# A change to a kernel

A Trainium2 kernel in raw Bass. Each change is traced through the code before it is run; then its result is given, and at the end why.

## The inputs

From the reference program:

~~~python
D_MODEL = 1024
BATCH = 1
SEQ = 512
DEPTH = 2
GRID_W = 64
CTX_LEN = 256
EPS = 1e-6
FOURIER_HEADS = 4
FOURIER_HEAD_DIM = D_MODEL // 8
FOURIER_WIDTH = FOURIER_HEADS * FOURIER_HEAD_DIM
HEAD_DIM = 64
N_Q_HEADS = (D_MODEL // 2) // HEAD_DIM
N_KV_HEADS = 2
GQA_GROUP = N_Q_HEADS // N_KV_HEADS
ATTN_WIDTH = N_Q_HEADS * HEAD_DIM
KV_WIDTH = N_KV_HEADS * HEAD_DIM
Q_END = FOURIER_WIDTH + ATTN_WIDTH
IN_WIDTH = Q_END + 2 * KV_WIDTH
MIX_WIDTH = FOURIER_WIDTH + ATTN_WIDTH
WINDOW = 128
BLOCK = 128
ROPE_THETA = 10000.0
POOL_WINDOWS = (2, 4, 8, 16)
POOL_GROUP = D_MODEL // len(POOL_WINDOWS)
FFN_HIDDEN = ((-(-8 * D_MODEL // 3)) + 255) // 256 * 256
N_EVEN = (DEPTH + 1) // 2
N_ODD = DEPTH // 2
DEPTH_2 = 1
MEM_LEN = 256
NSA_HEADS = 8
NSA_KV_HEADS = 2
NSA_GROUP = NSA_HEADS // NSA_KV_HEADS
SB_HEADS = 8
MIX_WIDTH_2 = (NSA_HEADS + SB_HEADS) * HEAD_DIM
CMP_LEN = 32
CMP_STRIDE = 16
CMP_HIDDEN = 256
SEL_BLOCK = 64
SEL_TOPK = 16
WINDOW_2 = 512
Q_BLOCK = 128
def setup_inputs(seed=0):
    out = dict(first_inputs(seed))
    for name, value in second_inputs(seed + 1).items():
        if name != "x":
            out[name + "_2"] = value
    return out
def setup_inputs(seed=0):
    import zlib
    import numpy as np
    out = dict(_drawn_inputs(seed))
    spreads = {}
    factors = {'ctx': 3.263,
     'norm_mix_g': 3.261,
     'attn_sink': 64.0,
     'nsa_q_norm_2': 8.0,
     'nsa_kc_norm_2': 8.0,
     'nsa_ks_norm_2': 8.0,
     'nsa_kw_norm_2': 8.0,
     'cmp_pos_k_2': 8.0,
     'cmp_pos_v_2': 3.285,
     'mem_x_norm_2': 8.0,
     'mem_kv_norm_2': 8.0,
     'mem_q_norm_2': 8.0,
     'mem_k_norm_2': 8.0,
     'ffn2_norm_2': 3.237}
    for name, (base, spread) in spreads.items():
        noise = np.random.default_rng([zlib.crc32(name.encode()), seed]).standard_normal(out[name].shape)
        drawn = base * np.exp(spread * noise) if base else spread * noise
        out[name] = __import__('jax').numpy.asarray(drawn.astype(out[name].dtype))
    for name, factor in factors.items():
        out[name] = (out[name] * factor).astype(out[name].dtype)
    return out
~~~

## The kernel

This version passes the check below. Parts that the changes do not touch are left out, as marked.

~~~python
from contextlib import ExitStack
import numpy as np
import concourse.bass as bass
from concourse import mybir
ALU = mybir.AluOpType
ACT = mybir.ActivationFunctionType
AXX = mybir.AxisListType.X
F32 = mybir.dt.float32
F32R = mybir.dt.float32r
BF16 = mybir.dt.bfloat16
I32 = mybir.dt.int32
P = 128
T = 512
# ... lines 14 to 19 left out
SLOT = 2048
NEG = -1e30
EPS = 1e-6
# ... lines 23 to 31 left out
CST = {"ident": 0, "ones": 128, "bd": 256, "eps": 384, "one": 385, "freq": 386, "valid": 387, "zero": 388, "half": 389, "pick": 390, "sign1": 394, "sign2": 396}
NCST = 398
# ... lines 34 to 50 left out
    def up(self, *keys):
        return self._raise(1, keys)
# ... lines 53 to 58 left out
        self.kind, self.src, self.tag = kind, src, tag
# ... lines 60 to 65 left out
        src = A["ada_w"][layer, k * 256:(k + 1) * 256, j * 1024:(j + 1) * 1024]
# ... lines 67 to 120 left out
def program(nc, A, out, tables):
    ctx = ExitStack()
    with ctx:
        def signal(name):
            return Signal(ctx.enter_context(nc.semaphore(name)), tables.setdefault(name, {}))
        MM, ST, SC, PT, AO = (signal(n) for n in ("pe_product", "pe_statistic", "pe_scores", "pe_turned", "pe_attended"))
        WHI, AX, AE, EX, AF = (signal(n) for n in ("act_weight_hi", "act_split", "act_copied", "act_exp", "act_function"))
        WLO, VX, VE, VS, VA, VF = (signal(n) for n in ("dve_weight_lo", "dve_split", "dve_copied", "dve_softmax",
                                                       "dve_modulation", "dve_result"))
# ... lines 130 to 136 left out
        def sb(name, shape, dt=F32, stack=ctx):
            return stack.enter_context(nc.sbuf_tensor(name, shape, dt))
# ... lines 139 to 141 left out
        pb = [ps[:, i * 512:(i + 1) * 512] for i in range(8)]
# ... lines 143 to 147 left out
        raw = [sbr(f"raw{i}", [P, SLOT]) for i in range(2)]
        acc = sbr("acc", [P, 1024])
        vec = sbr("vec", [P, NVEC])
        cst = sbr("cst", [P, NCST])
# ... lines 152 to 158 left out
        tmp = [sbr(f"tmp{i}", [P, 512]) for i in range(4)]
        ssum = sbr("ssum", [P, 512])
        sm = sbr("sm", [P, 2, 16])
        hs = sbr("hs", [P, 6, 8])
# ... lines 163 to 168 left out
        part = ExitStack()
# ... lines 170 to 176 left out
        part = ExitStack()
# ... lines 178 to 210 left out
        q2 = sb("q2", [P, 4, T], F32, second)
        ksT = sb("ksT", [P, 2, T], F32, second)
        kwT = sb("kwT", [P, 2, T], F32, second)
# ... lines 214 to 216 left out
        rcol = sb("rcol", [P, 4], F32, second)
# ... lines 218 to 220 left out
        kcC = sb("kcC", [P, 2 * NCMP], F32, second)
        vcC = sb("vcC", [32, 256], F32, second)
        hid = sb("hid", [P, 2, 2 * NCMP], F32, second)
        part = ExitStack()
        kcr = sb("kcr", [P, 2, T], F32, part)
        kb = sb("kb", [P, 16, 2 * NCMP], F32, part)
        kbh = sb("kbh", [P, 16, 2 * NCMP], F32R, part)
        kbl = sb("kbl", [P, 16, 2 * NCMP], F32R, part)
# ... lines 229 to 234 stand in the diff
        pr2 = sb("pr2", [P, 2, 4, T], F32, part)
        pt2 = sb("pt2", [P, 2, 4 * T], F32, part)
        part.close()
        second.close()
        part = ExitStack()
        qm = sb("qm", [P, 2, T], F32, part)
        pr3 = sb("pr3", [P, 2, 4, LC], F32, part)
        pt3 = sb("pt3", [P, 2, 2 * T], F32, part)
# ... lines 243 to 248 left out
        gq8, eh = cf[:, 0:1], hs[:, 5, 0:4]
# ... lines 250 to 252 left out
        ident = cst[:, 0:128]
        def v_(name, c=0, w=1):
            return vec[:, VEC[name][0] + c:VEC[name][0] + c + w]
        def k_(name):
            return cst[:, CST[name]:CST[name] + 1]
# ... lines 258 to 268 left out
        before = {c: chunks[i - 1] for i, c in enumerate(chunks) if i}
# ... lines 270 to 277 left out
        def act_weights(e, u):
            while at["act"] < len(worder) and worder[at["act"]] <= u:
# ... lines 280 to 284 left out
                e.copy(wh[k % 2][:, 0:n], raw[i % 2][:, 0:n]).then_inc(*WHI.up(i))
# ... lines 286 to 291 left out
        def pool_unit(e, i):
            layer, j, k = units[i].tag
            e.wait_ge(*RAW[i % 2][i])
            for kk in range(2):
                w = raw[i % 2][:, kk * 1024:(kk + 1) * 1024]
# ... lines 297 to 300 left out
                else:
                    e.tensor_scalar(w, w, col, None, ALU.mult).then_inc(*GA.up(("row", i, kk)))
                    e.wait_ge(*GA["row", i, kk])
                    e.tensor_tensor(acc[:, :], acc[:, :], w, ALU.add).then_inc(
                        *GA.up((i, kk), *([i, ("sum", layer, j, k)] if kk else [])))
        def dve_units(e, u):
            while at["dve"] <= u:
# ... lines 308 to 316 left out
                elif units[i].kind == "ada":
                    layer, j, k = units[i].tag
                    e.wait_ge(*RAW[i % 2][i])
                    for kk in range(2):
# ... lines 321 to 327 left out
                        else:
                            e.wait_ge(*(VA[i, 0] if kk else rows_summed(max(p for p in range(i) if units[p].kind == "ada"), 1)))
                            e.scalar_tensor_tensor(out=acc[:, :], in0=w, scalar=col, in1=acc[:, :], op0=ALU.mult,
                                                   op1=ALU.add).then_inc(*VA.up((i, kk), *([i, ("sum", layer, j, k)] if kk else [])))
# ... lines 332 to 367 left out
        def pe_modulation(e, layer, j, bank=7):
# ... lines 369 to 374 left out
        def dve_modulation(e, layer, j, bank=7):
            e.wait_ge(*MM["ada", layer, j])
            e.transpose(pb[bank][:, 256:512], pb[bank][:, 0:256]).then_inc(*VA.up(("turned", layer, j)))
            e.wait_ge(*VA["turned", layer, j])
            e.tensor_tensor(ada[layer][:, j * 8:j * 8 + 8], pb[bank][:, 256:512:32], v_("ab1" if layer else "ab0", j * 8, 8),
                            ALU.add).then_inc(*VA.up(("m", layer, j)))
# ... lines 381 to 395 left out
        def pe_proj(e, bank, u, col, src_h, src_l, stage=None, nk=NC, k0=0, start=True, stop=True, n=T, kw=0):
# ... lines 397 to 422 left out
        def pe_sums(e, key, src, heads, n, at=0):
# ... lines 424 to 427 left out
            m.then_inc(*ST.up(("sums", key)))
        def act_root(e, key, i, heads, n, mean, at=0):
            nb = (n + P - 1) // P
            w = P if nb > 1 else n
            e.wait_ge(*ST["sums", key])
            e.activation(hs[0:w, i, 0:nb * heads], pb[7][0:w, at:at + nb * heads], ACT.Sqrt,
                         bias=cst[0:w, CST["eps"]:CST["eps"] + 1], scale=1.0 / mean).then_inc(*AF.up(("root", key)))
        def dve_token_term(e, stage):
            e.wait_ge(*(AF["root", stage] if stage == 3 else ST["sums", stage]))
            e.tensor_scalar(eh, pb[7][:, 0:4], EPS / D, EPS * EPS, ALU.mult, ALU.add).then_inc(*VF.up(("token term", stage)))
        def dve_head_mean(e, key, i, stage):
            e.wait_ge(*ST["sums", key])
            e.wait_ge(*VF["token term", stage])
            e.scalar_tensor_tensor(out=hs[:, i, :].rearrange("p (b h) -> p b h", h=2),
                                   in0=pb[7][:, 8 * i:8 * i + 8].rearrange("p (b h) -> p b h", h=2), scalar=1.0 / 64,
                                   in1=eh.unsqueeze(2).broadcast_to([P, 4, 2]), op0=ALU.mult, op1=ALU.add).then_inc(
                                       *VF.up(("mean", key)))
        def act_head_root(e, key, i):
            e.wait_ge(*VF["mean", key])
            e.activation(hs[:, i, :], hs[:, i, :], ACT.Sqrt).then_inc(*AF.up(("root", key)))
        def act_head_in(e, key, bank, dst, sq):
            e.wait_ge(*MM["in2", key])
            e.activation(tmp[sq][:, :], pb[bank], ACT.Square).then_inc(*AF.up(("square", key)))
            e.copy(dst, pb[bank]).then_inc(*AE.up(("raw", key)))
        def dve_inverse(e, key, i, heads, n):
            nb = (n + P - 1) // P
            w = P if nb > 1 else n
            h = hs[0:w, i, 0:nb * heads]
            e.wait_ge(*AF["root", key])
            e.reciprocal(h, h).then_inc(*VF.up(("inverse", key)))
        def pe_spread(e, key, i, heads, n, bank, o=0):
# ... lines 459 to 465 left out
            m.then_inc(*ST.up(("spread", key)))
        def act_squares(e, key, src, n, ready, tmp_free, ssum_free):
            e.wait_ge(*ready)
            for c in range(NC):
                if c == 0:
                    if ssum_free:
                        e.wait_ge(*ssum_free)
                    e.activation(ssum[:, 0:n], src[:, c, 0:n], ACT.Square).then_inc(*AF.up(("square", key, c)))
                else:
                    if c > 2:
                        e.wait_ge(*VF["square", key, c - 2])
                    elif tmp_free:
                        e.wait_ge(*tmp_free)
                    e.activation(tmp[2 + c % 2][:, 0:n], src[:, c, 0:n], ACT.Square).then_inc(*AF.up(("square", key, c)))
        def dve_squares(e, key, n):
            for c in range(1, NC):
                e.wait_ge(*AF["square", key, c])
                if c > 1:
                    e.wait_ge(*VF["square", key, c - 1])
                e.tensor_tensor(ssum[:, 0:n], ssum[:, 0:n], tmp[2 + c % 2][:, 0:n], ALU.add).then_inc(*VF.up(("square", key, c)))
# ... lines 486 to 493 left out
        def dve_norm(e, key, src, n, factor, shift, dh, dl, bank):
# ... lines 495 to 499 left out
            e.wait_ge(*ST["spread", key])
# ... lines 501 to 516 left out
        def dve_head_scaled(e, key, src, gain, n, bank=6):
            e.wait_ge(*ST["spread", key])
            e.scalar_tensor_tensor(out=src, in0=src, scalar=gain, in1=pb[bank][:, 0:n], op0=ALU.mult,
                                   op1=ALU.mult).then_inc(*VF.up(("normed", key)))
        def pe_head_spread(e, key, i, n, bank=6):
            e.wait_ge(*VF["inverse", key])
            pe_spread(e, key, i, 2, n, bank)
        def pe_rope(e, key, rot, src, n=T, bank=5):
            e.matmul(pb[bank][:, 0:n], rot, src, start=True, stop=True).then_inc(*ST.up(("rot", key)))
        def dve_rope(e, key, i, src, cos, sin, scale, n=T, bank=5):
            e.wait_ge(*ST["rot", key])
            e.scalar_tensor_tensor(out=tmp[i][:, 0:n], in0=pb[bank][:, 0:n], scalar=scale, in1=sin, op0=ALU.mult,
                                   op1=ALU.mult).then_inc(*VF.up(("rotated", key)))
            e.scalar_tensor_tensor(out=src, in0=src, scalar=scale, in1=cos, op0=ALU.mult, op1=ALU.mult).then_inc(
                *VF.up(("rope a", key)))
            e.wait_ge(*VF["rope a", key])
            e.tensor_tensor(src, src, tmp[i][:, 0:n], ALU.add).then_inc(*VF.up(("rope", key)))
        def dve_rope_landed(e, key, i, src, other, landed, cos, sin, scale, name):
# ... lines 535 to 538 left out
            e.scalar_tensor_tensor(out=src, in0=src, scalar=scale, in1=cos, op0=ALU.mult, op1=ALU.mult).then_inc(
                *VF.up(("rope a", key)))
            e.wait_ge(*VF["rope a", key])
            e.tensor_tensor(src, src, tmp[i][:, :], ALU.add).then_inc(*VF.up(("rope", key)))
# ... lines 543 to 577 left out
        def dve_max(e, J):
            for g in range(J.heads):
# ... lines 580 to 583 left out
                else:
                    e.tensor_reduce(m, ps[:, o:o + J.width], AXX, ALU.max).then_inc(*VS.up((J.name, "raw max", J.n, g)))
                    e.wait_ge(*VS[J.name, "raw max", J.n, g])
# ... lines 587 to 599 left out
        def dve_scale(e, J):
            nh = J.heads
            rs, es = sm[:, J.par, 4:4 + nh], sm[:, J.par, 8:8 + nh]
            if J.sink is not None:
                e.wait_ge(*EX[J.name, "sink", J.n, nh - 1])
                e.tensor_tensor(rs, rs, es, ALU.add).then_inc(*VS.up((J.name, "sum", J.n)))
# ... lines 606 to 608 left out
            e.reciprocal(rs, rs).then_inc(*VS.up((J.name, "inverse", J.n)))
            e.wait_ge(*VS[J.name, "inverse", J.n])
# ... lines 611 to 621 left out
        def pe_turn(e, J, banks=(4, 5, 7)):
            e.wait_ge(*VS[J.name, "diagonal", J.n])
            for k, group in score_groups(J):
                if k >= len(banks):
                    e.wait_ge(*turned(J, k - len(banks)))
                bank = pb[banks[k % len(banks)]]
# ... lines 628 to 669 left out
        def dve_residual(e, stage, c, bank, coef):
            e.wait_ge(*MM[stage, "out", c])
            e.scalar_tensor_tensor(out=xT[:, c, :], in0=pb[bank], scalar=coef, in1=xT[:, c, :], op0=ALU.mult,
                                   op1=ALU.add).then_inc(*VF.up((stage, "residual", c)))
        def act_square(e, stage, c):
# ... lines 675 to 677 left out
            if c > 2:
                e.wait_ge(*VF["square", stage, c - 2])
            dst = ssum if c == 0 else tmp[2 + c % 2]
            e.activation(dst[:, :], xT[:, c, :], ACT.Square).then_inc(*AF.up(("square", stage, c)))
        def dve_square(e, stage, c):
            if c:
                e.wait_ge(*AF["square", stage, c])
                if c > 1:
                    e.wait_ge(*VF["square", stage, c - 1])
                e.tensor_tensor(ssum[:, :], ssum[:, :], tmp[2 + c % 2][:, :], ALU.add).then_inc(*VF.up(("square", stage, c)))
        def act_split_x(e, key, c, gain, dh=xh):
            e.activation(dh[:, c, :], xT[:, c, :], ACT.Identity, scale=gain).then_inc(*AX.up((key, c)))
        def dve_split_x(e, key, c, gain, dh=xh, dl=xl):
# ... lines 691 to 904 left out
            e.tensor_tensor(x[:, :, 0:256], x[:, :, 0:256], x[:, :, 256:512], ALU.add).then_inc(*VF.up(("sums", n)))
# ... lines 906 to 1118 left out
        def pe_mix_out(e, name, stage):
            for n in range(4):
                u = of[name, n]
                e.wait_ge(*WLO[u])
                for cc in range(2):
# ... lines 1124 to 1127 left out
                    pe_proj(e, c % 2, u, cc * P, xh, xl, stage if c == 0 else None, NC - k0, k0, k0 == 0, kw=k0).then_inc(
# ... lines 1129 to 1147 left out
        GATE_BANK, GATE_COPY = (5, 4), (tmp[3], ssum)
# ... lines 1149 to 1165 left out
        def act_gate_copy(e, f, i):
            e.wait_ge(*(ST["sums", NORMED[f][0]] if i else VF["square", "out", 7] if f == 1 else GP["square", "pool", 5]))
# ... lines 1168 to 1178 left out
        def pe_first_gates(e, f):
# ... lines 1180 to 1188 left out
            if f == 1:
                e.wait_ge(*VF["square", stage, 7])
                pe_sums(e, stage, ssum, 1, T)
            pe_proj(e, GATE_BANK[0], u, 0, *gained[f], ("pre", f)).then_inc(*MM.up((f, 0)))
            if f == 2:
                e.wait_ge(*AF["square", "pool", 7])
                e.wait_ge(*GP["square", "pool", 5])
# ... lines 1196 to 1200 left out
            m.then_inc(*ST.up(("turned", "shift", f)))
            e.wait_ge(*VF["inverse", stage])
            pe_spread(e, stage, 1, 1, T, 6)
            pe_proj(e, GATE_BANK[1], u, P, *gained[f]).then_inc(*MM.up((f, 1), ("w", u)))
        def pe_pool_sums(e):
# ... lines 1206 to 1208 left out
            m.then_inc(*ST.up(("sums", "pool")))
# ... lines 1210 to 1214 left out
        def dve_shifted(e, f):
            e.wait_ge(*ST["turned", "shift", f])
# ... lines 1217 to 1219 left out
        def pe_ffn(e, f, stage):
            for g in range(NF // 2):
# ... lines 1222 to 1225 left out
                elif g == 0:
# ... lines 1227 to 1230 left out
                    if f == 4:
                        e.wait_ge(*VF["square", "memory", 7])
# ... lines 1233 to 1241 left out
                for cc in range(2):
# ... lines 1243 to 1250 left out
                    if i == 0 and f == 4:
                        e.wait_ge(*VF["inverse", "memory"])
# ... lines 1253 to 1319 left out
        def dve_gate(e, f, i):
# ... lines 1321 to 1326 left out
            src, roots = (GATE_COPY[i][:, :], pb[6]) if f < 3 else (pb[i % 2], rsx)
            e.tensor_tensor(tmp[i % 2][:, :], src, roots, ALU.mult).then_inc(*VF.up(("gate", f, i)))
        def dve_ffn(e, f, coef, each):
            for g in range(NF // 2):
# ... lines 1331 to 1344 left out
                if g == 0 and f == 4:
                    e.wait_ge(*ST["spread", "memory"])
                    e.tensor_copy(rsx, pb[6]).then_inc(*VF.up("roots"))
                    e.wait_ge(*VF["roots"])
# ... lines 1349 to 1359 left out
                    e.tensor_tensor(t, pb[2 + cc], t, ALU.mult).then_inc(*VF.up(("up", f, i)))
# ... lines 1361 to 1434 left out
        def pe_pool(e):
# ... lines 1436 to 1441 left out
            e.wait_ge(*VF["square", 1, 7])
# ... lines 1443 to 1453 left out
        def act_pool_square(e, c):
# ... lines 1455 to 1457 left out
            if 2 < c < 6:
                e.wait_ge(*GP["square", "pool", c - 2])
            dst = ssum if c == 0 else tmp[2 + c % 2] if c < 6 else tmp[c - 6]
            e.activation(dst[:, :], xT[:, c, :], ACT.Square).then_inc(*AF.up(("square", "pool", c)))
# ... lines 1462 to 1472 left out
        def dve_pool(e):
# ... lines 1474 to 1481 left out
            e.tensor_tensor(cf[:, 40:48], ada[1][:, 16:24], v_("pscale", 0, 8), ALU.mult).then_inc(*VF.up("pool gains"))
            dve_inverse(e, 1, 0, 1, T)
            e.wait_ge(*AE["pool", "shift", 1])
            e.wait_ge(*VF["inverse", 1])
# ... lines 1486 to 1501 left out
        def pool_squares(e, stage, parts, n=NC - 1):
            for c in range(1, n):
                e.wait_ge(*AF["square", stage, c])
                if c > 1:
                    e.wait_ge(*GP["square", stage, c - 1])
                e.tensor_tensor(ssum[:, :], ssum[:, :], parts[c % 2], ALU.add).then_inc(*GP.up(("square", stage, c)))
        def act_both(e, c):
# ... lines 1509 to 1512 left out
            e.activation(dst, xT[:, c, :], ACT.Square, scale=v_("fin", c)).then_inc(*AF.up(("ss2", c)))
            act_split_x(e, "n3", c, cf[:, c:c + 1])
        def dve_both(e, c):
            if c:
# ... lines 1517 to 1519 left out
                e.tensor_tensor(ss2, ss2, tmp[c % 2][:, :], ALU.add).then_inc(*VF.up(("ss2", c)))
            dve_split_x(e, "n3", c, cf[:, c:c + 1])
        def pe_both_sums(e):
            e.wait_ge(*VF["square", 2, 7])
# ... lines 1524 to 1526 left out
            m.then_inc(*ST.up("both sums"))
        def act_both_root(e):
            h, h2 = hs[:, 2, 0:4], hs[:, 2, 4:8]
            e.wait_ge(*ST["both sums"])
            e.activation(h, pb[7][:, 0:4], ACT.Sqrt, bias=k_("eps"), scale=1.0 / D).then_inc(*AF.up("root first"))
            e.wait_ge(*VF["second mean"])
            e.activation(h2, h2, ACT.Sqrt, bias=k_("eps")).then_inc(*AF.up("root second"))
        def dve_both_inverse(e):
            h, h2 = hs[:, 2, 0:4], hs[:, 2, 4:8]
            e.wait_ge(*AF["root first"])
            e.reciprocal(h, h).then_inc(*VF.up("inverse first"))
            e.wait_ge(*VF["inverse first"])
            e.scalar_tensor_tensor(out=h2, in0=pb[7][:, 4:8], scalar=1.0 / D, in1=h, op0=ALU.mult, op1=ALU.mult).then_inc(
                *VF.up("second half mean"))
            e.wait_ge(*VF["second half mean"])
            e.tensor_tensor(h2, h2, h, ALU.mult).then_inc(*VF.up("second mean"))
            e.wait_ge(*AF["root second"])
            e.reciprocal(h2, h2).then_inc(*VF.up("inverse second"))
            e.wait_ge(*VF["inverse second"])
            e.tensor_tensor(h2, h2, h, ALU.mult).then_inc(*VF.up("inverse both"))
        def pe_both_spread(e):
            e.wait_ge(*VF["inverse both"])
            pe_spread(e, "second", 2, 1, T, 6, o=4)
            pe_spread(e, "first", 2, 1, T, 5)
        def dve_both_spread(e):
            e.wait_ge(*ST["spread", "second"])
            e.tensor_copy(rsx, pb[6]).then_inc(*VF.up("both roots"))
            e.wait_ge(*ST["spread", "first"])
            for c in range(NC):
                e.scalar_tensor_tensor(out=xT[:, c, :], in0=xT[:, c, :], scalar=v_("fin", c), in1=pb[5], op0=ALU.mult,
                                       op1=ALU.mult).then_inc(*VF.up(("final", c)))
            e.wait_ge(*VF["both roots"])
        def pe_head_sums(e, key, sq, at, free, n=T):
# ... lines 1560 to 1565 stand in the diff
        def pe_cmp(e, z, k):
            u = of["cmp", z, k]
            hi, lo = halves(u)
            e.wait_ge(*WLO[u])
            if k == 0:
                e.wait_ge(*VX["blocks", z])
            for kk in range(8):
                m = mm3(e, pb[3][0:2 * NCMP, 0:256], kbh[:, 8 * k + kk, :], kbl[:, 8 * k + kk, :], hi[:, kk, :], lo[:, kk, :],
                        k == 0 and kk == 0, k == 1 and kk == 7)
            m.then_inc(*MM.up(("w", u), *([("cmp", z)] if k else [])))
        def pe_cmp_turn(e, z):
            e.wait_ge(*AF["gelu", z])
            for f in range(2):
                m = e.transpose(pb[3][:, f * 64:f * 64 + 2 * NCMP], hidt[0:2 * NCMP, f * P:(f + 1) * P],
                                cst[0:2 * NCMP, 0:2 * NCMP])
            m.then_inc(*ST.up(("turned", "hid", z)))
        def pe_w_in(e):
            u = of["q2", 0]
            e.wait_ge(*WLO[u])
            e.wait_ge(*VF[3, "residual", 5])
            pe_proj2(e, (0, 1), u, xh, xl, "n4", [("in2", "q0"), ("in2", "q1")])
            e.wait_ge(*VF["square", 3, 7])
            pe_sums(e, 3, ssum, 1, T)
# ... lines 1589 to 1600 stand in the diff
                for b in range(4):
                    m = e.matmul(pb[bank][:, b * P:(b + 1) * P], sel[rows33, b * P:(b + 1) * P], src, start=True, stop=True)
                m.then_inc(*ST.up(("angles", z)))
            u = of["q2", 2]
# ... lines 1605 to 1644 stand in the diff
                m = mm3(e, pb[0][0:24, :], hi[:, k, P:P + 24], lo[:, k, P:P + 24], xh[:, k, :], xl[:, k, :], k == 0, k == NC - 1)
            m.then_inc(*MM.up(("in2", "gates"), ("w", u)))
            e.wait_ge(*AE["raw", "kw"])
            e.wait_ge(*AE["hid", 0])
            e.wait_ge(*LAND["w2c"]["w2c"])
            for f in range(2):
                m = e.matmul(pb[1][:, 0:2 * NCMP], w2c[:, 0, f, :], hid[:, f, :], start=f == 0, stop=f == 1)
            m.then_inc(*MM.up(("in2", "kc")))
            e.wait_ge(*VE["scaled", "vw"])
            e.wait_ge(*AE["values", "vs"])
            pe_values(e, "vw", tmp[0], T, 4)
            pe_cmp(e, 1, 0)
            n = 2 * NCMP
            for s, name in enumerate(("sq", "sk")):
                for y in range(2):
                    u = of[name, y]
                    sides = name == "sq" and y == 1
                    if not sides:
                        e.wait_ge(*WLO[u])
                    for cc in range(2):
# ... lines 1665 to 1667 left out
                        if name == "sq" and c == 0:
                            e.wait_ge(*VE["scaled", "gates"])
                        elif name == "sq" and c == 1:
# ... lines 1671 to 1673 left out
                        else:
                            e.wait_ge(*VE["sq", 2 + c])
                        pe_proj(e, cc, u, cc * P, xh, xl).then_inc(*MM.up(("in2", name, c), *([("w", u)] if cc else [])))
                        if name == "sq" and c == 0:
                            pe_head_sums(e, "kc", 0, 0, VF["mean", "kw"], n)
                        elif name == "sq" and c == 1:
                            for b in range(4):
                                m = e.transpose(pb[2][:, b * 24:(b + 1) * 24], tmp[1][0:24, b * P:(b + 1) * P], cst[0:24, 0:24])
                            m.then_inc(*ST.up(("turned", "gates")))
                            e.wait_ge(*VF["normed", "kw"])
                            pe_head_spread(e, "kc", 3, n)
                        elif name == "sq" and c == 2:
# ... lines 1686 to 1688 left out
                    if name == "sq" and y == 0:
                        pe_cmp(e, 1, 1)
                    elif name == "sq":
# ... lines 1692 to 1699 left out
            for tb in range(4):
                e.wait_ge(*(AF["sigmoid"], AE["hid", 1], AE["values", "vw"], AE["sv", (0, 0)])[tb])
# ... lines 1702 to 1713 left out
        def act_late_values(e, tb):
            e.wait_ge(*MM["sv", 1, tb])
            e.activation(vsb[:, tb, 256:512], late_values(tb), ACT.Identity, scale=rcol[:, tb:tb + 1]).then_inc(
# ... lines 1717 to 1725 left out
        def act_hid(e, z):
            e.wait_ge(*ST["turned", "hid", z])
            if z:
                e.wait_ge(*MM["in2", "kc"])
            e.copy(hid[:, :, :], pb[3][:, 0:128].rearrange("p (f n) -> p f n", f=2)[:, :, 0:2 * NCMP]).then_inc(
                *AE.up(("hid", z)))
        def act_w_in(e):
            n = 2 * NCMP
            act_ahead(e, of["q2", 0])
            act_head_in(e, "q0", 0, q2[:, 0, :], 0)
            act_head_in(e, "q1", 1, q2[:, 1, :], 1)
# ... lines 1737 to 1761 stand in the diff
            act_hid(e, 0)
            act_ahead(e, of["cmp", 1, 0])
            e.wait_ge(*MM["in2", "kc"])
            e.copy(kcC[:, :], pb[1][:, 0:n]).then_inc(*AE.up("kc"))
            e.wait_ge(*AE["kc"])
            e.wait_ge(*ST["turned", "vw"])
            e.activation(tmp[0][:, 0:n], kcC[:, :], ACT.Square).then_inc(*AF.up(("square", "kc")))
            act_values(e, "vw", pb[4], T, v2w)
            act_ahead(e, of["sq", 0])
            act_root(e, "kc", 3, 2, n, 64)
            e.wait_ge(*ST["turned", "gates"])
            e.activation(gts[:, :, :], pb[2][:, 0:96].rearrange("p (a b) -> p a b", a=4), ACT.Sigmoid).then_inc(*AF.up("sigmoid"))
            act_weight_sides(e, of["sq", 1])
            act_gelu(e, 1)
            act_ahead(e, of["sq", 1])
# ... lines 1777 to 1782 left out
            for tb in range(4):
                e.wait_ge(*MM["sv", 0, tb])
                e.activation(vsb[:, tb, 0:256], pb[2 + tb % 3][:, 0:256], ACT.Identity,
                             scale=rcol[:, tb:tb + 1]).then_inc(*AE.up(("sv", (0, tb))))
# ... lines 1787 to 1789 left out
        def dve_angles(e):
# ... lines 1791 to 1796 left out
            pi = float(np.float32(3.1415925))
# ... lines 1798 to 1800 left out
            step(e.tensor_scalar(ang, ang, cst[rows33, CST["freq"]:CST["freq"] + 1], None, ALU.mult))
            for parts in turns():
                last()
                step(e.tensor_scalar(ni, ang, float(parts[0]), None, ALU.mult))
                last()
                step(e.tensor_copy(nf, ni))
                for p in parts[1:]:
                    last()
                    step(e.scalar_tensor_tensor(out=ang, in0=nf, scalar=-float(p), in1=ang, op0=ALU.mult, op1=ALU.add))
# ... lines 1810 to 1812 left out
            step(e.tensor_scalar(nf, ang, float(np.pi / 2), None, ALU.add))
            last()
            step(e.tensor_scalar(an[rows33, 3, :], nf, pi, float(-2 * np.pi), ALU.is_gt, ALU.mult))
            last()
            step(e.tensor_tensor(nf, nf, an[rows33, 3, :], ALU.add))
            last()
            e.tensor_scalar(nf, nf, pi, -pi, ALU.min, ALU.max).then_inc(*VF.up("angles"))
        def dve_compressed(e, z, key):
            e.wait_ge(*MM["in2", key])
            e.tensor_tensor(kcr[:, z, :], pb[z], rsm[:, :], ALU.mult).then_inc(*VF.up(("compressed", z)))
        def dve_blocks(e, z):
            e.wait_ge(*VF["compressed", z])
            for j in range(2):
                rows = slice(j * 64, (j + 1) * 64)
                for par in range(2):
                    for half in range(2):
# ... lines 1829 to 1832 left out
                        m = e.tensor_tensor(dst, src[:, par], pe, ALU.add)
# ... lines 1834 to 1839 left out
        def dve_stick_in(e, name, c):
            e.wait_ge(*MM["in2", name, c])
            if name == "sq":
                e.scalar_tensor_tensor(out=qsT[:, c, :], in0=pb[c % 2], scalar=0.125, in1=rsm[:, :], op0=ALU.mult,
                                       op1=ALU.mult).then_inc(*VE.up((name, c)))
            else:
                e.tensor_tensor(ksbT[:, c, :], pb[c % 2], rsm[:, :], ALU.mult).then_inc(*VE.up((name, c)))
        def dve_scaled(e, key, dst, src, factor, free):
            e.wait_ge(*MM["in2", key])
            e.wait_ge(*free)
            e.tensor_tensor(dst, src, factor, ALU.mult).then_inc(*VE.up(("scaled", key)))
        second_rope = {"q0": (q2[:, 0, :], 0, 2), "q1": (q2[:, 1, :], 1, 3), "q2": (q2[:, 2, :], 2, 2), "q3": (q2[:, 3, :], 3, 3),
                       "ks": (ksT[:, 0, :], 0, 2), "kw": (kwT[:, 0, :], 1, 3)}
        def pool_second_pairs(e, key):
            src, slot, _ = second_rope[key]
            e.wait_ge(*VF["normed", key])
# ... lines 1856 to 1858 left out
                for to, by in ((o, o + 8), (o + 8, o)):
                    e.dma_start(pairs2[to:to + 8, slot, :], src[by:by + 8]).then_inc(
                        *PAIRS[slot].landed((key, to), *([key] if to == 72 else [])))
        def dve_second_rope(e, key):
            src, slot, i = second_rope[key]
            dve_rope_landed(e, key, i, src, pairs2[:, slot, :], PAIRS[slot][key], C2, S2, 0.125 if key[0] == "q" else 1.0,
                            "sign2")
        def dve_w_in(e):
# ... lines 1867 to 1919 stand in the diff
            dve_inverse(e, "kc", 3, 2, n)
            dve_stick_in(e, "sq", 0)
            dve_head_scaled(e, "kc", kcC[:, :], v_("gkc"), n)
            dve_stick_in(e, "sq", 1)
            dve_weight_sides(e, of["sq", 1])
            dve_ahead(e, of["sq", 1])
            for j in range(2):
                dve_rope(e, ("kc", j), 2 + j, kcC[:, j * NCMP:(j + 1) * NCMP], C2[:, 31:T:16], S2[:, 31:T:16], 1.0, NCMP, 5 + 2 * j)
            dve_stick_in(e, "sq", 2)
            dve_stick_in(e, "sq", 3)
# ... lines 1930 to 1935 left out
        def pool_positions(e):
            e.wait_ge(*ST["both sums"])
# ... lines 1938 to 1942 left out
        def pool_w_in(e):
# ... lines 1944 to 1950 left out
            e.wait_ge(*ST["angles", 1])
# ... lines 1952 to 1955 left out
            for key, dst in (("ks", ksT), ("kw", kwT)):
# ... lines 1957 to 1960 left out
        def nsa_jobs():
            jobs, k = [], 0
            for i in range(4):
                for j in range(2):
                    for br in range(3):
                        def scores(g, i=i, j=j, br=br):
                            h = 4 * j + g
                            r = slice((h % 2) * 64, (h % 2) * 64 + 64)
                            q = q2[r, h // 2, i * P:(i + 1) * P]
                            if br == 0:
                                return [(q, kcC[r, j * NCMP:(j + 1) * NCMP], 0, NCMP)]
                            kk = (ksT if br == 1 else kwT)[r, 0 if h % 2 == j else 1, :]
# ... lines 1973 to 2032 left out
        def act_stick_logs(e, n):
            e.wait_ge(*EX["abs", n])
            e.activation(ze[n % 2], ze[n % 2], ACT.Exp, scale=-1.0).then_inc(*EX.up(("small", n)))
            e.wait_ge(*EX["small", n])
            e.activation(ze[n % 2], ze[n % 2], ACT.Ln, bias=k_("one")).then_inc(*EX.up(("log", n)))
        def dve_stick_logs(e, n):
# ... lines 2039 to 2046 left out
            e.scalar_tensor_tensor(out=zs[par], in0=stick_scores(n), scalar=0.0, in1=ze[par], op0=ALU.max, op1=ALU.add).then_inc(
# ... lines 2048 to 2052 left out
            if i == 3:
                e.tensor_tensor(u[:, :, P:2 * P], z[:, :, 2 * P:3 * P], z[:, :, 3 * P:4 * P], ALU.add).then_inc(
                    *VS.up(("stick", "later", n)))
                e.wait_ge(*VS["stick", "later", n])
                e.tensor_tensor(u[:, :, 0:P], z[:, :, P:2 * P], u[:, :, P:2 * P], ALU.add).then_inc(*VS.up(*last))
            else:
                e.tensor_tensor(u[:, :, 0:P], z[:, :, 2 * P:3 * P], z[:, :, 3 * P:4 * P], ALU.add).then_inc(*VS.up(*last))
        def pe_stick_sums(e, n):
            par = n % 2
            e.wait_ge(*VS["stick", "sums", n])
# ... lines 2063 to 2117 left out
        def pe_second_attention(e):
            e.wait_ge(*LAND["ksT"]["ksT"])
            e.wait_ge(*LAND["kwT"]["kwT"])
# ... lines 2121 to 2219 left out
        def pe_memory(e):
# ... lines 2221 to 2223 left out
            e.wait_ge(*VF["square", "out2", 7])
# ... lines 2225 to 2227 left out
            pe_proj(e, 3, u, P, nh, nl, nk=4, k0=4, kw=4, start=False).then_inc(*MM.up(("in2", "qm1"), ("w", u)))
# ... lines 2229 to 2231 left out
            e.wait_ge(*VF["normed", "qm0"])
# ... lines 2233 to 2260 left out
        def act_memory(e):
# ... lines 2262 to 2278 left out
            for c in range(NC):
# ... lines 2280 to 2283 left out
                if c > 2:
                    e.wait_ge(*GP["square", "memory", c - 2])
                dst = tmp[2 + c % 2] if c else ssum
                e.activation(dst[:, :], xT[:, c, :], ACT.Square).then_inc(*AF.up(("square", "memory", c)))
        def dve_memory(e):
            e.tensor_scalar(gq8, v_("gmq"), 0.125, None, ALU.mult).then_inc(*VF.up("gain"))
# ... lines 2290 to 2293 left out
            e.wait_ge(*AE["raw", "qm0"])
# ... lines 2295 to 2297 left out
            e.wait_ge(*AE["raw", "qm1"])
# ... lines 2299 to 2319 left out
            e.wait_ge(*AF["square", "memory", 7])
            e.wait_ge(*GP["square", "memory", 6])
            e.tensor_tensor(ssum[:, :], ssum[:, :], tmp[3][:, :], ALU.add).then_inc(*VF.up(("square", "memory", 7)))
# ... lines 2323 to 2374 left out
        def _(e):
# ... lines 2376 to 2391 left out
            e.tensor_tensor(cf[:, 0:8], v_("fin", 0, 8), v_("n1", 0, 8), ALU.mult).then_inc(*VF.up("first gains"))
# ... lines 2393 to 2425 left out
def constants():
    f = np.float32
    r = np.arange(P)
    cst = np.zeros((P, NCST), f)
# ... lines 2430 to 2437 left out
    cst[:32, CST["freq"]] = np.tile(freq, 4)
# ... lines 2439 to 2532 left out
~~~

## The check

Each version is built for the chip and then run in the instruction-level simulator with its race detector on. The run must end, and the outputs must be finite and agree with the reference within bounds. A version can fail by a data race, a semaphore race, a deadlock, NaN or inf, wrong values, a read of memory that it has not written, or a refusal by the build. The simulator fills memory that was never written with NaN and refuses most reads of bytes that still belong to an earlier tile.

## Change 1, to the kernel above

~~~diff
--- before.py
+++ after.py
@@ -229,6 +229,7 @@
         rsm = sb("rsm", [P, T], F32, part)
         sel = sb("sel", [P, T], F32, part)
         hidt = sb("hidt", [P, 256], F32, part)
+        eht = sb("eht", [P, T], F32, part)
         pairs2 = sb("pairs2", [P, 4, T], F32, part)
         part.close()
         part = ExitStack()
@@ -1560,6 +1561,24 @@
             e.wait_ge(*free)
             e.wait_ge(*AF["square", key])
             pe_sums(e, key, tmp[sq], 2, n, at)
+        def pe_head_totals(e, key, sq, bank):
+            e.wait_ge(*AF["square", key])
+            e.matmul(pb[bank], cst[:, CST["bd"]:CST["bd"] + P], tmp[sq][:, :], start=True, stop=True).then_inc(
+                *ST.up(("sums", key)))
+        def dve_head_totals(e, key, sq, bank):
+            e.wait_ge(*ST["sums", key])
+            e.scalar_tensor_tensor(out=tmp[sq][:, :], in0=pb[bank], scalar=1.0 / 64, in1=eht[:, :], op0=ALU.mult,
+                                   op1=ALU.add).then_inc(*VF.up(("mean", key)))
+        def act_head_totals(e, key, sq):
+            e.wait_ge(*VF["mean", key])
+            e.activation(tmp[sq][:, :], tmp[sq][:, :], ACT.Sqrt).then_inc(*AF.up(("root", key)))
+        def dve_head_factors(e, key, sq, src, gain):
+            e.wait_ge(*AF["root", key])
+            e.reciprocal(tmp[sq][:, :], tmp[sq][:, :]).then_inc(*VF.up(("inverse", key)))
+            e.wait_ge(*VF["inverse", key])
+            e.wait_ge(*AE["raw", key])
+            e.scalar_tensor_tensor(out=src, in0=src, scalar=gain, in1=tmp[sq][:, :], op0=ALU.mult, op1=ALU.mult).then_inc(
+                *VF.up(("normed", key)))
         def pe_rope2(e, key, src, n=T, normed=None, bank=5):
             e.wait_ge(*VF["normed", normed or key])
             pe_rope(e, key, b2("rot"), src, n, bank)
@@ -1589,12 +1608,9 @@
             u = of["q2", 1]
             e.wait_ge(*WLO[u])
             pe_proj(e, 2, u, 0, xh, xl).then_inc(*MM.up(("in2", "q2")))
-            pe_head_sums(e, "q0", 0, 8, VF["token term", 3])
-            pe_head_sums(e, "q1", 1, 16, VF["token term", 3])
             pe_proj(e, 3, u, P, xh, xl).then_inc(*MM.up(("in2", "q3"), ("w", u)))
-            e.wait_ge(*VF["inverse", 3])
+            e.wait_ge(*AF["root", 3])
             pe_spread(e, 3, 0, 1, T, 6)
-            pe_head_sums(e, "q2", 2, 24, VF["mean", "q1"])
             e.wait_ge(*LAND["sel"]["sel"])
             for z, src, bank in ((0, ang, 4), (1, nf, 5)):
                 e.wait_ge(*AF["sin", z])
@@ -1605,40 +1621,39 @@
             e.wait_ge(*WLO[u])
             e.wait_ge(*AE["raw", "q0"])
             pe_proj(e, 0, u, 0, xh, xl).then_inc(*MM.up(("in2", "kc raw")))
-            pe_head_sums(e, "q3", 3, 32, VF["mean", "q2"])
-            e.wait_ge(*VF["roots in"])
-            pe_head_spread(e, "q0", 1, T, 6)
+            e.wait_ge(*AF["token terms"])
+            pe_head_totals(e, "q0", 0, 6)
             e.wait_ge(*AE["angles", 0])
-            pe_head_spread(e, "q1", 2, T, 4)
+            pe_head_totals(e, "q1", 1, 4)
             e.wait_ge(*AE["raw", "q1"])
             pe_proj(e, 1, u, P, xh, xl).then_inc(*MM.up(("in2", "vc raw"), ("w", u)))
             e.wait_ge(*AE["angles", 1])
-            pe_head_spread(e, "q2", 3, T, 5)
+            pe_head_totals(e, "q2", 2, 5)
             e.wait_ge(*AE["raw", "q2"])
-            pe_head_spread(e, "q3", 4, T, 2)
+            pe_head_totals(e, "q3", 3, 2)
             u = of["ks"]
             e.wait_ge(*WLO[u])
             e.wait_ge(*VF["compressed", 0])
             pe_proj(e, 0, u, 0, xh, xl).then_inc(*MM.up(("in2", "ks")))
             e.wait_ge(*VF["normed", "q3"])
             pe_proj(e, 2, u, P, xh, xl).then_inc(*MM.up(("in2", "vs"), ("w", u)))
-            pe_head_sums(e, "ks", 0, 8, VF["normed", "q3"])
+            e.wait_ge(*VF["normed", "q3"])
+            pe_head_totals(e, "ks", 0, 6)
             e.wait_ge(*AE["raw", "q3"])
             pe_cmp(e, 0, 0)
             e.wait_ge(*VE["scaled", "vs"])
             pe_values(e, "vs", tmp[1], T, 4)
-            pe_head_spread(e, "ks", 1, T, 6)
             u = of["kw"]
             e.wait_ge(*WLO[u])
             e.wait_ge(*VF["compressed", 1])
             pe_proj(e, 1, u, 0, xh, xl).then_inc(*MM.up(("in2", "kw"), ("w", u)))
             pe_cmp(e, 0, 1)
-            pe_head_sums(e, "kw", 1, 16, VF["mean", "ks"])
+            e.wait_ge(*VF["mean", "ks"])
+            pe_head_totals(e, "kw", 1, 6)
             u = of["vw"]
             e.wait_ge(*WLO[u])
             pe_proj(e, 2, u, 0, xh, xl).then_inc(*MM.up(("in2", "vw")))
             pe_cmp_turn(e, 0)
-            pe_head_spread(e, "kw", 2, T, 6)
             e.wait_ge(*AE["raw", "ks"])
             hi, lo = halves(u)
             for k in range(NC):
@@ -1737,25 +1752,27 @@
             act_root(e, 3, 0, 1, T, D)
             act_ahead(e, of["q2", 1])
             act_head_in(e, "q2", 2, q2[:, 2, :], 2)
-            act_head_root(e, "q0", 1)
-            act_head_root(e, "q1", 2)
+            e.wait_ge(*VF["roots in"])
+            e.activation(eht[:, :], pb[6], ACT.Square, scale=float(np.sqrt(EPS))).then_inc(*AF.up("token terms"))
             act_head_in(e, "q3", 3, q2[:, 3, :], 3)
-            act_head_root(e, "q2", 3)
             for z, dst, bank in ((0, S2, 4), (1, C2, 5)):
                 e.wait_ge(*ST["angles", z])
                 e.copy(dst[:, :], pb[bank]).then_inc(*AE.up(("angles", z)))
             act_ahead(e, of["q2", 2])
-            act_head_root(e, "q3", 4)
+            for c in range(4):
+                act_head_totals(e, f"q{c}", c)
             act_blocks(e, 0)
             act_ahead(e, of["ks"])
+            e.wait_ge(*VF["normed", "q0"])
             act_head_in(e, "ks", 0, ksT[:, 0, :], 0)
-            act_head_root(e, "ks", 1)
+            act_head_totals(e, "ks", 0)
             act_ahead(e, of["cmp", 0, 0])
             act_values(e, "vs", pb[4], T, v2s)
             act_ahead(e, of["kw"])
+            e.wait_ge(*VF["normed", "q1"])
             act_head_in(e, "kw", 1, kwT[:, 0, :], 1)
             act_ahead(e, of["cmp", 0, 1])
-            act_head_root(e, "kw", 2)
+            act_head_totals(e, "kw", 1)
             act_blocks(e, 1)
             act_gelu(e, 0)
             act_ahead(e, of["vw"])
@@ -1867,53 +1884,43 @@
             n = 2 * NCMP
             gq = v_("gq")
             dve_ahead(e, of["q2", 0])
-            dve_token_term(e, 3)
-            dve_inverse(e, 3, 0, 1, T)
-            e.wait_ge(*VF["inverse", 3])
-            e.tensor_copy(rcol[:, :], hs[:, 0, 0:4]).then_inc(*VF.up("root columns"))
             dve_ahead(e, of["q2", 1])
-            e.wait_ge(*ST["sums", "q1"])
-            for c in range(2):
-                dve_head_mean(e, f"q{c}", 1 + c, 3)
-            for c in range(2):
-                dve_inverse(e, f"q{c}", 1 + c, 2, T)
             e.wait_ge(*ST["spread", 3])
-            e.tensor_copy(rsm[:, :], pb[6]).then_inc(*VF.up("roots in"))
-            dve_head_mean(e, "q2", 3, 3)
-            dve_inverse(e, "q2", 3, 2, T)
+            e.reciprocal(rsm[:, :], pb[6]).then_inc(*VF.up("roots in"))
+            e.reciprocal(rcol[:, :], hs[:, 0, 0:4]).then_inc(*VF.up("root columns"))
             dve_ahead(e, of["q2", 2])
             dve_compressed(e, 0, "kc raw")
-            dve_head_mean(e, "q3", 4, 3)
-            dve_head_scaled(e, "q0", q2[:, 0, :], gq, T, 6)
-            dve_inverse(e, "q3", 4, 2, T)
-            dve_head_scaled(e, "q1", q2[:, 1, :], gq, T, 4)
+            dve_head_totals(e, "q0", 0, 6)
+            dve_head_totals(e, "q1", 1, 4)
             dve_blocks(e, 0)
+            for c in range(2):
+                dve_head_factors(e, f"q{c}", c, q2[:, c, :], gq)
             dve_compressed(e, 1, "vc raw")
+            dve_head_totals(e, "q2", 2, 5)
+            dve_head_totals(e, "q3", 3, 2)
+            for c in range(2, 4):
+                dve_head_factors(e, f"q{c}", c, q2[:, c, :], gq)
             dve_blocks_low(e, 0)
-            dve_head_scaled(e, "q2", q2[:, 2, :], gq, T, 5)
-            dve_head_scaled(e, "q3", q2[:, 3, :], gq, T, 2)
             e.wait_ge(*AE["angles", 1])
             dve_second_rope(e, "q0")
             dve_ahead(e, of["ks"])
             dve_second_rope(e, "q1")
             dve_second_rope(e, "q2")
             dve_second_rope(e, "q3")
-            dve_scaled(e, "vs", tmp[1][:, :], pb[2], rsm[:, :], ST["sums", "q1"])
-            dve_head_mean(e, "ks", 1, 3)
-            dve_inverse(e, "ks", 1, 2, T)
+            dve_scaled(e, "vs", tmp[1][:, :], pb[2], rsm[:, :], VF["normed", "q1"])
+            dve_head_totals(e, "ks", 0, 6)
             dve_ahead(e, of["cmp", 0, 0])
-            dve_head_scaled(e, "ks", ksT[:, 0, :], v_("gks"), T)
+            dve_head_factors(e, "ks", 0, ksT[:, 0, :], v_("gks"))
             dve_ahead(e, of["kw"])
             dve_blocks(e, 1)
             dve_ahead(e, of["cmp", 0, 1])
             dve_second_rope(e, "ks")
-            dve_head_mean(e, "kw", 2, 3)
-            dve_inverse(e, "kw", 2, 2, T)
+            dve_head_totals(e, "kw", 1, 6)
             dve_blocks_low(e, 1)
             dve_ahead(e, of["vw"])
-            dve_scaled(e, "vw", tmp[0][:, :], pb[2], rsm[:, :], ST["sums", "ks"])
-            dve_head_scaled(e, "kw", kwT[:, 0, :], v_("gkw"), T)
-            dve_scaled(e, "gates", tmp[1][0:24, :], pb[0][0:24, :], rsm[0:24, :], ST["sums", "kw"])
+            dve_scaled(e, "vw", tmp[0][:, :], pb[2], rsm[:, :], VF["normed", "ks"])
+            dve_head_factors(e, "kw", 1, kwT[:, 0, :], v_("gkw"))
+            dve_scaled(e, "gates", tmp[1][0:24, :], pb[0][0:24, :], rsm[0:24, :], VF["normed", "kw"])
             dve_ahead(e, of["cmp", 1, 0])
             dve_second_rope(e, "kw")
             dve_ahead(e, of["sq", 0])
~~~

### Trace

1. Hunks in order.
 - New `eht` [P,512] F32 between `hidt` and `pairs2`.
 - New helpers `pe_head_totals`, `dve_head_totals`, `act_head_totals` and `dve_head_factors`. They work on `tmp[sq]`, `eht`, a bank, and ST/VF/AF keys `sums`, `mean`, `root`, `inverse`, `normed`.
 - PE: the sums into pb[7] and the head spreads go. Block-diagonal products go to banks 6, 4, 5, 2 for q0..q3 and 6 for ks and kw. The stage 3 spread waits on `AF["root", 3]`.
 - ACT: new write of `eht` from pb[6], in-place roots on `tmp`, waits on `normed` before ks and kw.
 - DVE: `rsm` and `rcol` become reciprocals, and the scaling goes through `tmp`.

2. Space. The first part holds 4096 (`kcr`) + 3×3968 (`kb`, `kbh`, `kbl`) + 2048 + 2048 + 1024 + 8192 = 29312 bytes per partition, with NCMP 31. With `eht` it is 31360. The next part is `pr2` 16384 + `pt2` 16384 = 32768. The new total stays below the part that replaces it, so these two parts' maximum does not rise.

3. Arithmetic. The old token term was `EPS / D` times the sum plus `EPS * EPS`, i.e. EPS·(mean + EPS). pb[6] now holds root = sqrt(mean + EPS), and Square with scale sqrt(EPS) gives the same value. `rsm` and `rcol` are 1/root, as before. Sum/64 + `eht`, root, reciprocal, gain reproduces the old head factor. The printed CST offsets give `bd` 128 columns (256 to 383); its contents are set in left-out lines, and the name and the passing head sums fit a block diagonal of 64s. The operands are legal: fp32 matmul into one bank, and one PSUM input per VectorE instruction.

4. First use of `eht`. ACT writes it after `VF["roots in"]`. PE waits `AF["token terms"]` before `pe_head_totals(e, "q0", 0, 6)`, and DVE waits `ST["sums", key]` before reading. The chain orders write before read, and also orders the ACT read of pb[6] before PE overwrites it. DVE's own read of pb[6] is ordered by `roots in`.

5. Is `hs[:, 0, 0:4]` safe for `rcol`? ACT writes it and raises `("root", 3)`; PE waits for that and raises `("spread", 3)`; DVE waits for that. Nothing printed inverts it in place any more, and both consumers take the reciprocal themselves.

6. Does `dve_compressed(e, 0, "kc raw")` read `rsm` with no same-engine wait? The Trainium skill says the DRAIN does not make a same-engine read-after-write safe. The removed `dve_inverse(e, "q2", ...)` used to wait on an ACT root that itself followed `roots in`. Now only `MM["in2", "kc raw"]` is printed, and PE issues that product before waiting on `token terms`. Between them stands `dve_ahead(e, of["q2", 2])`. A low split needs the ACT high part, and ACT's matching `act_ahead(e, of["q2", 2])` comes after its `e.wait_ge(*VF["roots in"])`. With matching rules that WHI wait carries the ordering. The bodies of both ahead functions are left out, so this rests on their pairing and remains the weakest link.

7. Bank reuse.
 - Bank 4: q1 waits `AE["angles", 0]`. The later `pe_values` waits `VE["scaled", "vs"]`, after DVE's read, and PE has already waited on `normed q3`.
 - Bank 5: q2 waits `AE["angles", 1]`.
 - Bank 2: q3 waits `AE["raw", "q2"]`; vs then waits `VF["normed", "q3"]`, past the mean of q3.
 - Bank 6: ks waits on `normed q3`, past the mean of q0; kw waits `VF["mean", "ks"]`; the kc spread follows `normed kw`.
 - Bank 7: its only uses here are stage 3, read before `AF["root", 3]`, and kc, guarded by that wait, as far as the printed lines show.

8. `tmp[0]` and `tmp[1]`. The ks square into `tmp[0]` waits `normed q0`, the last reader. `vs` into `tmp[1]` waits `normed q1`. For the kw square into `tmp[1]`, `normed q1` alone would not protect the vs values. However, `act_head_in` also waits `MM["in2", "kw"]`, which PE issues after `pe_values(e, "vs", ...)`. The skill states that matmuls complete in program order, so those reads are finished. `vw` waits `normed ks` and gates wait `normed kw`.

9. `tmp[2]` and `tmp[3]` are rope scratch for q0 and q1 while also factors for q2 and q3. Both factors are consumed before the first rope. The wait on VF `inverse q3` passes `normed q2`, and the wait on `rope a` of q0 passes `normed q3` before rope q1 writes `tmp[3]`. Rope input `q2[:, 0, :]` is ordered through Pool: it waits `normed`, and DVE takes the landed pairs.

10. Deadlock, early section. PE produces q2 and q3, then spread 3, needing only ACT's root. DVE makes `rsm`; ACT, past `act_ahead(q2,1)`, makes `eht`, then q3, angles and `act_ahead(q2,2)`. PE goes through kc raw, totals q0 and totals q1. DVE does mean q0, mean q1 and blocks, then waits for roots, which ACT forms right after each mean. PE meanwhile does vc raw and totals q2 and q3; DVE continues with compressed 1, means q2 and q3. No edge runs backwards.

11. Deadlock, late section. PE's vs product needs `normed q3`. DVE forms mean ks after scaled vs, and PE issues totals ks right after the vs product. ACT's square of ks needs only the ks product, made earlier. For kw, PE runs `pe_cmp(e, 0, 1)` and then totals. DVE's ahead calls and `blocks 1` precede mean kw, and ACT's `act_ahead(cmp 0 1)` precedes its root. `act_blocks(e, 1)` then releases `dve_blocks_low(e, 1)`. The chain terminates.

12. Removed signals: token term 3, inverse 3, head spreads q0..kw. The printed later waits use `VF["mean", "kw"]`, `VF["normed", ...]` and `AF["root", ...]`, which the new helpers still raise. Waits in left-out lines cannot be checked.

13. Aliasing in the next part. `eht` spans bytes 21120 to 23168, inside the first half of `pt2`. Its last read is mean kw. Second attention begins by waiting for `kwT` landed, which follows kw's normalisation.

14. Weighing. No printed line yields a failure. The riskiest access is the `rsm` read in step 6, closed by the high-weight wait in `dve_ahead`; the riskiest new buffer is `eht`, closed by `e.wait_ge(*AF["token terms"])`. The forecast is a pass, with a data race as the main residual.

Verdict before the run: it passes the check (chance of passing: 77 in 100).

### Result

The version passed the check.

## Why change 1 passed

A near version failed with a data race:

~~~text
RaceCondition: Single-core race (core 0)
WRITE(tmp1) without proper synchronization with prior op READ(tmp1) which is DVE instruction #918, but this WRITE is only synchronized with DVE instructions through #917.
Prior Instruction I-4957 : DVE TensorScalarPtr wait:S[act_copied]>=65 out=[dt.float32@kwT_set:[[1024, 128], [1, 512]]] in=[dt.float32@kwT_set:[[1024, 128], [1, 512]], dt.float32@vec_set+203:[[278, 128], [1, 1]], dt.float32@tmp1_set:[[512, 128], [1, 512]]] op0=AluOpType.mult reverse0=False op1=AluOpType.mult reverse1=False apply_transpose=False is_tensor_scalar_addr=False is_scalar_tensor_tensor=True is_tensor_tensor_scan=False negate_second_output=False  update:S[dve_result]++1
[cut]
~~~

From that version to this one:

~~~diff
--- before.py
+++ after.py
@@ -1908,5 +1908,5 @@
             dve_second_rope(e, "q2")
             dve_second_rope(e, "q3")
-            dve_scaled(e, "vs", tmp[1][:, :], pb[2], rsm[:, :], ST["sums", "q1"])
+            dve_scaled(e, "vs", tmp[1][:, :], pb[2], rsm[:, :], VF["normed", "q1"])
             dve_head_totals(e, "ks", 0, 6)
             dve_ahead(e, of["cmp", 0, 0])
@@ -1919,7 +1919,7 @@
             dve_blocks_low(e, 1)
             dve_ahead(e, of["vw"])
-            dve_scaled(e, "vw", tmp[0][:, :], pb[2], rsm[:, :], ST["sums", "ks"])
+            dve_scaled(e, "vw", tmp[0][:, :], pb[2], rsm[:, :], VF["normed", "ks"])
             dve_head_factors(e, "kw", 1, kwT[:, 0, :], v_("gkw"))
-            dve_scaled(e, "gates", tmp[1][0:24, :], pb[0][0:24, :], rsm[0:24, :], ST["sums", "kw"])
+            dve_scaled(e, "gates", tmp[1][0:24, :], pb[0][0:24, :], rsm[0:24, :], VF["normed", "kw"])
             dve_ahead(e, of["cmp", 1, 0])
             dve_second_rope(e, "kw")
~~~

The change turns `tmp[0]` and `tmp[1]` into head factors that VectorE itself reads last, in `dve_head_factors`, when it scales `src` by `in1=tmp[sq][:, :]`. The place most likely to break is the next VectorE write of the same buffer: `dve_scaled` for "vs", "vw" and "gates". What keeps it right is `e.wait_ge(*free)` with `VF["normed", "q1"]`, `VF["normed", "ks"]` and `VF["normed", "kw"]`, the increments of those last readers. Only the third is decisive: before "vs" and "vw" VectorE has already waited on `VF["rope a", key]` of q1 and of ks, which passes `normed q1` and `normed ks`.

The near version kept `ST["sums", ...]`. That fitted the old code, where the last reader of the squares was TensorE's `pe_head_sums`. In the new code `sums` only starts the factor chain. The message names the prior read: the multiply with output `kwT_set` and input `tmp1_set`, VectorE #918, while the write is synchronized only through #917. The write is therefore the "gates" scaling (the printed part of the message does not name it, but of the three calls that the repair changes only this one writes `tmp[1]` after that multiply). It directly follows the kw factors, and none of its printed waits covers `normed kw`.

The deciding rule comes from the message: the checker requires a wait or an explicit drain even between two VectorE instructions when the later one writes what the earlier one reads. The skill pages measure a same-engine read-after-write without a semaphore as unsafe; for this write after a read they give no measurement, so harm on a chip is not run.

The trace in hindsight. The forecast was right. Step 8 decided it: "`vw` waits `normed ks` and gates wait `normed kw`", and `vs` waits `normed q1`. It did not mark these waits as the riskiest place; step 14 chose `rsm` and `eht` instead.

Step 9 says "The wait on VF `inverse q3` passes `normed q2`". That holds, since VF increments follow VectorE's program order.

Step 7 says of bank 7 "Its only uses here are stage 3 [...] and kc"; even for the printed lines this holds only if "kc" takes in its rope, which the step does not name: `dve_rope` for `("kc", j)` uses bank 5 + 2·j, which is 7 for j = 1.

Step 11 says "ACT's square of ks needs only the ks product"; false, since `e.wait_ge(*VF["normed", "q0"])` stands before it, as step 8 says. ACT has already waited for the later `mean q3` before its root of q3, so no deadlock follows.

Step 2 took NCMP as 31 (consistent with `C2[:, 31:T:16]`, 31 columns); 29312 and 31360 recount. Steps 3, 6 and 12 rested on left-out lines. The pass settles step 6's `rsm` doubt for the checker only.

To carry over. When a scratch buffer's last reader moves from one engine to another, check that each later writer's waits name or pass the new last reader's increment, even when reader and writer share VectorE, where an explicit drain between the two serves too.
